# Delta-rule state decay moved to GpSimd, mask setup waits split by consumer, and product-stage weight loads moved to the sync queue

A Trainium2 kernel in raw Bass, reviewed for correctness before it was run.

## The reference

~~~python
import jax, jax.numpy as jnp
from jax import lax
import numpy as np
D_MODEL = 1024
BATCH = 1
SEQ = 2048
DEPTH = 1
CHUNK = 64
Q_BLOCK = 128
PLE_DIM = 256
GDN_HEADS = 4
GDN_DK = 128
GDN_DV = 128
CONV_WIDTH = 4
MLA_HEADS = 4
MLA_NOPE = 128
MLA_ROPE = 64
MLA_V = 128
Q_LORA = 384
KV_LORA = 256
ROPE_THETA = 10000.0
D_FF = -(-(8 * D_MODEL) // (3 * 256)) * 256
GDN_QK = GDN_HEADS * GDN_DK
GDN_VW = GDN_HEADS * GDN_DV
MIX_WIDTH = GDN_VW + MLA_HEADS * MLA_V
IN_SIZES = (GDN_QK, GDN_QK, GDN_VW, GDN_VW, GDN_HEADS, GDN_HEADS, Q_LORA, KV_LORA, MLA_ROPE)
IN_SPLITS = tuple(int(v) for v in np.cumsum(IN_SIZES)[:-1])
IN_WIDTH = int(sum(IN_SIZES))
ALPHA = (2.0 * DEPTH) ** 0.25
BETA = (8.0 * DEPTH) ** -0.25
LN_EPS = 1e-5
RMS_EPS = 1e-6
kernel_name = 'hymba_gdn_mla_deepnorm_ple_trunk'
def layer_norm(x, g, b):
    xf = x.astype(jnp.float32)
    mu = jnp.mean(xf, -1, keepdims=True)
    var = jnp.mean(jnp.square(xf - mu), -1, keepdims=True)
    return ((xf - mu) * lax.rsqrt(var + LN_EPS) * g + b).astype(x.dtype)
def rms_norm(x, g):
    xf = x.astype(jnp.float32)
    return (xf * lax.rsqrt(jnp.mean(xf * xf, -1, keepdims=True) + RMS_EPS) * g).astype(x.dtype)
def l2_norm(x):
    xf = x.astype(jnp.float32)
    return xf * lax.rsqrt(jnp.sum(xf * xf, -1, keepdims=True) + RMS_EPS)
def rope_tables(positions):
    inv_freq = ROPE_THETA ** (-jnp.arange(0, MLA_ROPE, 2, dtype=jnp.float32) / MLA_ROPE)
    ang = positions.astype(jnp.float32)[..., None] * inv_freq
    return jnp.cos(ang), jnp.sin(ang)
def apply_rope(x, cos, sin):
    x1, x2 = jnp.split(x.astype(jnp.float32), 2, axis=-1)
    return jnp.concatenate([x1 * cos - x2 * sin, x2 * cos + x1 * sin], -1).astype(x.dtype)
def causal_dwconv(x, w):
    return lax.conv_general_dilated(
        x, w[:, None, :].astype(x.dtype), window_strides=(1,),
        padding=[(CONV_WIDTH - 1, 0)], dimension_numbers=('NWC', 'WIO', 'NWC'),
        feature_group_count=x.shape[-1])
def gated_delta_rule(q, k, v, g, beta):
    B, S, H, DK = q.shape
    DV = v.shape[-1]
    N = S // CHUNK
    f32 = jnp.float32
    def chunks(t):
        t = t.astype(f32).reshape((B, N, CHUNK, H) + t.shape[3:])
        return jnp.moveaxis(t, (1, 3), (0, 2))
    q = chunks(q) * DK ** -0.5
    k = chunks(k)
    v = chunks(v)
    beta = chunks(beta)
    g = jnp.cumsum(chunks(g), axis=-1)
    tri_incl = jnp.tril(jnp.ones((CHUNK, CHUNK), bool))
    tri_strict = jnp.tril(jnp.ones((CHUNK, CHUNK), bool), -1)
    decay = jnp.exp(jnp.where(tri_incl, g[..., :, None] - g[..., None, :], -jnp.inf))
    k_beta = k * beta[..., None]
    lower = jnp.where(tri_strict, jnp.einsum('nbhid,nbhjd->nbhij', k_beta, k) * decay, 0.0)
    rhs = jnp.concatenate([v * beta[..., None], k_beta * jnp.exp(g)[..., None]], -1)
    sol = lax.linalg.triangular_solve(lower + jnp.eye(CHUNK, dtype=f32), rhs,
                                      left_side=True, lower=True, unit_diagonal=True)
    u, w = sol[..., :DV], sol[..., DV:]
    attn = jnp.where(tri_incl, jnp.einsum('nbhid,nbhjd->nbhij', q, k) * decay, 0.0)
    g_last = g[..., -1]
    q_dec = q * jnp.exp(g)[..., None]
    k_dec = k * jnp.exp(g_last[..., None] - g)[..., None]
    def step(state, xs):
        q_c, k_c, u_c, w_c, attn_c, gl = xs
        v_new = u_c - jnp.einsum('bhck,bhkv->bhcv', w_c, state)
        o = jnp.einsum('bhck,bhkv->bhcv', q_c, state) + jnp.einsum('bhij,bhjv->bhiv', attn_c, v_new)
        state = state * jnp.exp(gl)[..., None, None] + jnp.einsum('bhck,bhcv->bhkv', k_c, v_new)
        return state, o
    s0 = jnp.zeros((B, H, DK, DV), f32)
    _, o = lax.scan(step, s0, (q_dec, k_dec, u, w, attn, g_last))
    return jnp.moveaxis(o, (0, 2), (1, 3)).reshape(B, S, H, DV)
def mla_attention(q_nope, q_rope, k_nope, k_rope, v):
    S = q_nope.shape[1]
    scale = (MLA_NOPE + MLA_ROPE) ** -0.5
    frame_chunk = jnp.arange(S) // CHUNK
    outs = []
    for blk in range(S // Q_BLOCK):
        q0, q1 = blk * Q_BLOCK, (blk + 1) * Q_BLOCK
        s = (jnp.einsum('bqhd,bkhd->bhqk', q_nope[:, q0:q1], k_nope[:, :q1])
             + jnp.einsum('bqhd,bkd->bhqk', q_rope[:, q0:q1], k_rope[:, :q1])).astype(jnp.float32) * scale
        mask = frame_chunk[None, :q1] <= frame_chunk[q0:q1, None]
        prob = jax.nn.softmax(jnp.where(mask, s, -jnp.inf), axis=-1).astype(v.dtype)
        outs.append(jnp.einsum('bhqk,bkhd->bqhd', prob, v[:, :q1]))
    return jnp.concatenate(outs, axis=1)
def hybrid_layer(x, p_i, cos, sin, w_in, conv_w, a_log, dt_bias, gdn_norm_g, q_norm_g,
                 w_uq, kv_norm_g, w_ukv, w_out, ln1_g, ln1_b, w_gate_up, w_down,
                 ln2_g, ln2_b, w_ple, w_ple_gate):
    B, S, _ = x.shape
    h = x @ w_in
    q, k, v, z, b, a, c_q, c_kv, k_r = jnp.split(h, IN_SPLITS, axis=-1)
    qkv = jax.nn.silu(causal_dwconv(jnp.concatenate([q, k, v], -1), conv_w))
    q, k, v = jnp.split(qkv, [GDN_QK, 2 * GDN_QK], axis=-1)
    q = l2_norm(q.reshape(B, S, GDN_HEADS, GDN_DK))
    k = l2_norm(k.reshape(B, S, GDN_HEADS, GDN_DK))
    v = v.reshape(B, S, GDN_HEADS, GDN_DV)
    beta = jax.nn.sigmoid(b.astype(jnp.float32))
    g = -jnp.exp(a_log.astype(jnp.float32)) * jax.nn.softplus(a.astype(jnp.float32) + dt_bias)
    o_gdn = gated_delta_rule(q, k, v, g, beta)
    o_gdn = rms_norm(o_gdn, gdn_norm_g) * jax.nn.silu(z.reshape(B, S, GDN_HEADS, GDN_DV).astype(jnp.float32))
    qm = (rms_norm(c_q, q_norm_g) @ w_uq).reshape(B, S, MLA_HEADS, MLA_NOPE + MLA_ROPE)
    q_nope, q_rope = jnp.split(qm, [MLA_NOPE], axis=-1)
    q_rope = apply_rope(q_rope, cos[:, :, None, :], sin[:, :, None, :])
    kv = (rms_norm(c_kv, kv_norm_g) @ w_ukv).reshape(B, S, MLA_HEADS, MLA_NOPE + MLA_V)
    k_nope, v_m = jnp.split(kv, [MLA_NOPE], axis=-1)
    k_rope = apply_rope(k_r, cos, sin)
    o_mla = mla_attention(q_nope, q_rope, k_nope, k_rope, v_m)
    mix = jnp.concatenate([o_gdn.reshape(B, S, GDN_VW).astype(x.dtype),
                           o_mla.reshape(B, S, MLA_HEADS * MLA_V)], axis=-1) @ w_out
    x = layer_norm(ALPHA * x + mix, ln1_g, ln1_b)
    gate, up = jnp.split(x @ w_gate_up, 2, axis=-1)
    x = layer_norm(ALPHA * x + (jax.nn.silu(gate) * up) @ w_down, ln2_g, ln2_b)
    return x + jax.nn.sigmoid(x @ w_ple_gate) * (p_i @ w_ple)
def setup_inputs(seed: int = 0) -> dict:
    key = jax.random.key(seed)
    ks = jax.random.split(key, 24)
    f32 = jnp.float32
    nrm = lambda k, shape, scale: jax.random.normal(k, shape, f32) * scale
    x = jax.random.normal(ks[0], (BATCH, SEQ, D_MODEL), f32)
    p = jax.random.normal(ks[1], (DEPTH, BATCH, SEQ, PLE_DIM), f32)
    offset = jax.random.randint(ks[2], (BATCH, 1), 0, 64) * CHUNK
    positions = (offset + jnp.arange(SEQ, dtype=jnp.int32)[None, :]).astype(jnp.int32)
    dt = jnp.exp(jax.random.uniform(ks[3], (DEPTH, GDN_HEADS), f32) * (np.log(0.1) - np.log(1e-3)) + np.log(1e-3))
    return {
        'x': x,
        'p': p,
        'positions': positions,
        'w_in': nrm(ks[4], (DEPTH, D_MODEL, IN_WIDTH), D_MODEL ** -0.5),
        'conv_w': nrm(ks[5], (DEPTH, CONV_WIDTH, 2 * GDN_QK + GDN_VW), CONV_WIDTH ** -0.5),
        'a_log': jnp.log(jax.random.uniform(ks[6], (DEPTH, GDN_HEADS), f32, 1.0, 16.0)),
        'dt_bias': dt + jnp.log(-jnp.expm1(-dt)),
        'gdn_norm_g': 1.0 + nrm(ks[7], (DEPTH, GDN_DV), 0.1),
        'q_norm_g': 1.0 + nrm(ks[8], (DEPTH, Q_LORA), 0.1),
        'w_uq': nrm(ks[9], (DEPTH, Q_LORA, MLA_HEADS * (MLA_NOPE + MLA_ROPE)), Q_LORA ** -0.5),
        'kv_norm_g': 1.0 + nrm(ks[10], (DEPTH, KV_LORA), 0.1),
        'w_ukv': nrm(ks[11], (DEPTH, KV_LORA, MLA_HEADS * (MLA_NOPE + MLA_V)), KV_LORA ** -0.5),
        'w_out': nrm(ks[12], (DEPTH, MIX_WIDTH, D_MODEL), MIX_WIDTH ** -0.5 * BETA),
        'ln1_g': 1.0 + nrm(ks[13], (DEPTH, D_MODEL), 0.1),
        'ln1_b': nrm(ks[14], (DEPTH, D_MODEL), 0.02),
        'w_gate_up': nrm(ks[15], (DEPTH, D_MODEL, 2 * D_FF), D_MODEL ** -0.5),
        'w_down': nrm(ks[16], (DEPTH, D_FF, D_MODEL), D_FF ** -0.5 * BETA),
        'ln2_g': 1.0 + nrm(ks[17], (DEPTH, D_MODEL), 0.1),
        'ln2_b': nrm(ks[18], (DEPTH, D_MODEL), 0.02),
        'w_ple': nrm(ks[19], (DEPTH, PLE_DIM, D_MODEL), PLE_DIM ** -0.5),
        'w_ple_gate': nrm(ks[20], (DEPTH, D_MODEL, D_MODEL), D_MODEL ** -0.5),
    }
def reference(x, p, positions, w_in, conv_w, a_log, dt_bias, gdn_norm_g, q_norm_g, w_uq,
              kv_norm_g, w_ukv, w_out, ln1_g, ln1_b, w_gate_up, w_down, ln2_g, ln2_b,
              w_ple, w_ple_gate):
    cos, sin = rope_tables(positions)
    for i in range(DEPTH):
        x = hybrid_layer(x, p[i], cos, sin, w_in[i], conv_w[i], a_log[i], dt_bias[i],
                         gdn_norm_g[i], q_norm_g[i], w_uq[i], kv_norm_g[i], w_ukv[i],
                         w_out[i], ln1_g[i], ln1_b[i], w_gate_up[i], w_down[i],
                         ln2_g[i], ln2_b[i], w_ple[i], w_ple_gate[i])
    return x
_drawn_inputs = setup_inputs
def setup_inputs(seed=0):
    import zlib
    import numpy as np
    out = dict(_drawn_inputs(seed))
    spreads = {}
    factors = {'gdn_norm_g': 8.158, 'q_norm_g': 8.0, 'kv_norm_g': 8.0, 'ln1_b': 3.067, 'ln2_b': 3.242}
    for name, (base, spread) in spreads.items():
        noise = np.random.default_rng([zlib.crc32(name.encode()), seed]).standard_normal(out[name].shape)
        drawn = base * np.exp(spread * noise) if base else spread * noise
        out[name] = __import__('jax').numpy.asarray(drawn.astype(out[name].dtype))
    for name, factor in factors.items():
        out[name] = (out[name] * factor).astype(out[name].dtype)
    return out
~~~

## The kernel before

This version passed the check below.

Parts that the change does not touch are left out, as marked.

~~~python
from contextlib import ExitStack
import numpy as np
import concourse.bass as bass
from concourse import mybir
F32 = mybir.dt.float32
F32R = mybir.dt.float32r
I32 = mybir.dt.int32
ACT = mybir.ActivationFunctionType
ALU = mybir.AluOpType
AX = mybir.AxisListType
P = 128
D_MODEL = 1024
SEQ = 2048
CHUNK = 64
PLE_DIM = 256
HEADS = 4
ROPE = 64
Q_LORA = 384
KV_LORA = 256
D_FF = 2816
CONV_WIDTH = 4
ROPE_THETA = 10000.0
ALPHA = 2.0 ** 0.25
LN_EPS = 1e-5
RMS_EPS = 1e-6
NTOK = 512
BLOCKS = SEQ // NTOK
TILES = SEQ // P
KD = D_MODEL // P
KQ = Q_LORA // P
KC = KV_LORA // P
FT = D_FF // P
T_Q, T_K, T_V, T_Z = 0, HEADS, 2 * HEADS, 3 * HEADS
T_CQ = 4 * HEADS
T_CKV = T_CQ + KQ
T_KR = T_CKV + KC
N_IN = T_KR + 1
class Scope:
# ... lines 39 to 41 left out
    def sb(self, name, shape, dt=F32):
        return self.ctx.enter_context(self.nc.sbuf_tensor(f"{self.stage}_{name}", shape, dt))
    def ps(self, name, shape):
        return self.ctx.enter_context(self.nc.psum_tensor(f"{self.stage}_{name}", shape, F32))
    def sem(self, name):
        self.sems.append(self.nc.alloc_semaphore(f"{self.stage}_{name}"))
# ... lines 48 to 214 left out
def latents(nc, hT, positions, inv_freq, w_uq, w_ukv, gains, made, tables):
    NG = 14
    SCALE = float(P + ROPE) ** -0.5
    G_QN, G_KN, G_V = 2, 6, 10
    RING = 5
    MAGIC = 1.5 * 2.0 ** 23
# ... lines 221 to 223 left out
    PI_IN = 3.1415925
    with ExitStack() as ctx:
        s = Scope(nc, ctx, "lat")
        NQ = 2 * P + HEADS * P
        KL = KQ + KC
        NKV = 2 * HEADS * P
# ... lines 230 to 284 left out
        STEPS = 19
        FREQS = ROPE // 2
        ROTATE = (8, 10, 12)
# ... lines 288 to 290 left out
        def _(sp):
# ... lines 292 to 302 left out
            for t in range(BLOCKS):
                sp.dma_start(pos[t * FREQS:(t + 1) * FREQS], positions[tok[t]].partition_broadcast(FREQS)).then_inc(pos_loaded, 16)
            sp.dma_start(uq_raw, w_uq).then_inc(uq_loaded, 16)
            sp.dma_start(ukv_raw, w_ukv).then_inc(ukv_loaded, 16)
# ... lines 307 to 336 left out
        def _(pool):
# ... lines 338 to 342 left out
            for n, half in enumerate(range(0, P, ROPE)):
# ... lines 344 to 347 left out
                pool.affine_select(out=view, in_=view, compare_op=ALU.not_equal, fill=1.0, base=-half,
                                   pattern=[[-1, ROPE // 2]], channel_multiplier=1).then_inc(consts, 1)
            pool.wait_ge(small_loaded, 32)
            pool.wait_ge(pos_loaded, 16 * BLOCKS)
            steps = [
# ... lines 353 to 370 left out
        def _(pe):
# ... lines 372 to 404 left out
            def swap(t, g):
# ... lines 406 to 412 left out
                src = raw_r[:, g] if g < 2 else kr[:, t % 2]
                pe.matmul(turn_ps[0:rows], turn[0:rows, 0:rows], src, start=True, stop=True).then_inc(turned, 1)
            sums(0)
            pe.wait_ge(uq_ready, 1)
# ... lines 417 to 425 left out
        def _(act):
# ... lines 427 to 431 left out
            def roots(t):
# ... lines 433 to 435 left out
                for c, width in enumerate((Q_LORA, KV_LORA)):
                    act.activation(var[:, c], ssq_ps[:, c], ACT.Identity, scale=1.0 / width, bias=eps[:, 0:1]).then_inc(var_done, 1)
                act.wait_ge(var_done, 2 * t + 2)
                act.preload_act_table_set("natural_log_exp_and_others")
# ... lines 440 to 442 left out
            def angles():
# ... lines 444 to 446 left out
                act.wait_ge(abs_done, 1)
                act.activation(packed[:, 1], packed[:, 1], ACT.Sin, scale=-1.0, bias=half_pi[:, 0:1]).then_inc(packed_done, 1)
            def high(t):
                if t >= 2:
# ... lines 451 to 479 left out
        def _(dve):
# ... lines 481 to 517 left out
            ukv_dve()
            dve.wait_ge(small_loaded, 32)
            norm(0)
            low(0)
# ... lines 522 to 529 left out
def delta_rule(nc, hT, a_log, dt_bias, norm_g, mixT, blocks_L, blocks_U):
    BASE = 16
    NB = P // BASE
    LEVELS = (16, 32)
    NL = len(LEVELS)
    BETA, GCUM, BETA_G, K_DEC, GATE = range(5)
    with ExitStack() as ctx:
# ... lines 537 to 567 left out
        L = s.sb("L", [P, 3, HEADS, P])
# ... lines 569 to 572 left out
        Z = s.sb("Z", [P, HEADS, P])
        U = s.sb("U", [P, 2, HEADS, P])
        T = s.sb("T", [P, HEADS, P])
        attnT = s.sb("attnT", [P, 4, HEADS, P])
        wT = s.sb("wT", [P, 2, HEADS, P])
        u = s.sb("u", [P, 2, HEADS, P])
        qdT = s.sb("qdT", [P, 4, HEADS, P])
        S = s.sb("S", [P, 2, HEADS, P])
        vnew = s.sb("vnew", [P, HEADS, P])
        osq = s.sb("osq", [P, HEADS, P])
        ossq = s.sb("ossq", [P, HEADS])
        orn = s.sb("orn", [P, 4, HEADS])
        on = s.sb("on", [P, HEADS, P])
        mix = s.sb("mix", [P, 2, HEADS, P])
        b0, b1, b2, b3, solve0, solve1, step_ps, o_ps = [s.ps(f"b{n}", [P, HEADS, P]) for n in range(8)]
# ... lines 588 to 602 left out
        L_stored, inv_step, inv_stored = (s.sem(n) for n in ("L_stored", "inv_step", "inv_stored"))
        blk_loaded, u_loaded, stored = ([s.sem(f"{n}{b}") for b in range(2)] for n in ("blk_loaded", "u_loaded", "stored"))
        u_done = s.sem("u_done")
        t_copied, zp_done, z_done, yp_done, u_step, wu_done, wu_copied = (
            [s.sem(f"{n}{g}") for g in range(2)] for n in
            ("t_copied", "zp_done", "z_done", "yp_done", "u_step", "wu_done", "wu_copied"))
        ws_done, v_done, kv_done, s_done, o_done = (s.sem(n) for n in ("ws_done", "v_done", "kv_done", "s_done", "o_done"))
        ossq_done, olog_done, oroot_done, onewton = (s.sem(n) for n in ("ossq_done", "olog_done", "oroot_done", "onewton"))
        on_done, oT_done, mix_done = (s.sem(n) for n in ("on_done", "oT_done", "mix_done"))
        block = ctx.enter_context(nc.Block())
        PAIR = [slice(0, 2), slice(2, 4)]
        solve_ps = [solve0, solve1]
        N_MASKS = 3 + 2 + 2 * NL + 2 + 1
        PRE_GATE = 13
        INV = 1 + 2 * (BASE - 2)
# ... lines 618 to 625 left out
        def twice(ap):
            return ap.unsqueeze(1).broadcast_to([P, 2, P])
        def steps(first=None, base=None, solve=None, advance=None):
            for r in range(TILES + 3):
                m, e, n, t = (x if 0 <= x < TILES else None for x in (r, r - 1, r - 2, r - 3))
                yield m, e, n, t
        @block.sync
        def _(sp):
            def load(t):
                src = hT[T_Q:T_Z, :, P * t:P * t + P].rearrange("a p t -> p a t")
                sp.dma_start(qkv[:, t % 3], src).then_inc(loaded[t % 3], 16)
# ... lines 637 to 639 left out
            sp.dma_start(ba_raw[:], hT[T_KR, ROPE:ROPE + 2 * HEADS, :]).then_inc(ba_loaded, 16)
            sp.dma_start(bias[:], dt_bias.partition_broadcast(P)).then_inc(small_loaded, 16)
            sp.dma_start(rate[:], a_log.partition_broadcast(P)).then_inc(small_loaded, 16)
            sp.dma_start(gnorm[:], norm_g).then_inc(small_loaded, 16)
            for t in range(3):
                load(t)
# ... lines 646 to 679 left out
        def _(pool):
            n_put = [0]
            def put(out, in_, op, fill, base, pattern, mult):
                if n_put[0]:
                    pool.wait_ge(mask_sem, n_put[0])
                pool.affine_select(out=out, in_=in_, compare_op=op, fill=fill, base=base, pattern=pattern,
                                   channel_multiplier=mult).then_inc(mask_sem, 1)
                n_put[0] += 1
            pool.memset(ident[:], 0.0).then_inc(const_sem, 1)
            pool.memset(ones[:], 1.0).then_inc(const_sem, 1)
            pool.memset(eps_l2[:], RMS_EPS).then_inc(const_sem, 1)
            pool.memset(corner[:], 0.0).then_inc(const_sem, 1)
            pool.memset(ident_b[:], 0.0).then_inc(const_sem, 1)
            pool.wait_ge(const_sem, 5)
            put(ident[:], ident[:], ALU.not_equal, 1.0, 0, [[-1, P]], 1)
            halves = lambda ap: ap.rearrange("p (c f) -> p c f", c=2)
            put(halves(chunk[:]), halves(ones[:]), ALU.is_ge, 0.0, 0, [[-CHUNK, 2], [0, CHUNK]], 1)
            put(halves(chunk[:]), halves(chunk[:]), ALU.is_ge, 0.0, CHUNK - 1, [[CHUNK, 2], [0, CHUNK]], -1)
            put(upto[:], chunk[:], ALU.is_ge, 0.0, 0, [[1, P]], -1)
            put(below[:], chunk[:], ALU.is_gt, 0.0, 0, [[-1, P]], 1)
            for l, size in enumerate(LEVELS):
# ... lines 701 to 706 left out
            put(by_block(diag[:]), by_block(diag[:]), ALU.is_ge, 0.0, BASE - 1, [[BASE, NB], [0, BASE]], -1)
            put(ident_b[:], ident_b[:], ALU.not_equal, 1.0, 0, [[1, BASE], [-1, BASE]], 0)
            assert n_put[0] == N_MASKS
            def sums(m):
                reached(pool, turned_done, m - 1)
                pool.tensor_tensor(cums[:, m % 2], each(upto[:]), heads(of(m, GATE)), ALU.mult).then_inc(cums_done, 1)
            def substitute(e):
                b, n = e % 2, INV * e
                pool.wait_ge(blk_loaded[b], 16 * HEADS * (e // 2 + 1))
                reached(pool, inv_stored, 16 * (e - 1))
                low = blk[:, b].rearrange("p i j -> p j i")
                pool.tensor_tensor(inv[:, b], ident_b[:], low, ALU.subtract).then_inc(inv_step, 1)
                for k in range(1, BASE - 1):
                    shape = [HEADS * NB, k, BASE - 1 - k]
                    by = blk[:, b, k + 1:, k].unsqueeze(1).broadcast_to(shape)
                    row = inv[:, b, 0:k, k:k + 1].broadcast_to(shape)
                    to = part[:, 0:shape[1] * shape[2]].rearrange("p (j i) -> p j i", j=k)
                    rest = inv[:, b, 0:k, k + 1:]
                    pool.wait_ge(inv_step, n + 2 * k - 1)
                    pool.tensor_tensor(to, by, row, ALU.mult).then_inc(inv_step, 1)
# ... lines 727 to 735 left out
                pool.wait_ge(made_done, 3 * (m + 1))
                pool.tensor_tensor(dec[:, 0], dec[:, 0], heads(made[:, m % 2, 2]), ALU.mult).then_inc(masked, 1)
            def decayed(m):
                pool.wait_ge(eg_done, m + 1)
                reached(pool, o_done, 2 * (m - 3))
                pool.tensor_tensor(qdT[:, m % 4], qkv[:, m % 3, 0:HEADS], eg[:, m % 4], ALU.mult).then_inc(qd_done, 1)
            pool.wait_ge(pre, PRE_GATE + 1)
            for m, e, n, t in steps():
                if m is not None:
                    sums(m)
                if e is not None:
                    substitute(e)
                if m is not None:
                    decayed(m)
                    masks(m)
        @block.tensor
        def _(pe):
            def transposes(out, src, n0):
                for h in range(HEADS):
                    last = pe.transpose(out[:, h], src[:, n0 + h], ident[:])
                return last
            def pre_scalars():
                pe.wait_ge(mask_sem, N_MASKS)
                pe.wait_ge(ba_loaded, 16)
                for t in range(TILES):
                    last = pe.transpose(b0[:].rearrange("p h f -> p (h f)")[:, 8 * t:8 * t + 8],
                                        ba_raw[:, t * P:(t + 1) * P], ident[0:8, 0:8])
                last.then_inc(pre, 1)
                pe.wait_ge(pre, PRE_GATE)
                pe.matmul(b1[:, 0, 0:64], upto[:], soft[:, 2].rearrange("p t h -> p (t h)"), start=True, stop=True)
                pe.matmul(b2[:, 0, 0:64], chunk[:], soft[:, 2].rearrange("p t h -> p (t h)"), start=True, stop=True).then_inc(pre, 1)
                pe.wait_ge(pre, PRE_GATE + 6)
            def p_turn(m):
                pe.wait_ge(loaded[m % 3], 16 * (m // 3 + 1))
                reached(pe, kbg_done, m)
                reached(pe, kdec_done, m)
# ... lines 772 to 774 left out
            def p_turn_v(m):
# ... lines 776 to 780 left out
                pe.matmul(b3[:].rearrange("p h f -> p (h f)"), ones[:], cums[:, m % 2].rearrange("p h f -> p (h f)"),
                          start=True, stop=True).then_inc(turned_done, 1)
            def p_gram_k(m):
                pe.wait_ge(ssq_done, m + 1)
                for h in range(HEADS):
                    pe.matmul(b0[:, h], qkv[:, m % 3, HEADS + h], qkv[:, m % 3, HEADS + h], start=True, stop=True)
            def p_gram_q(m):
                pe.wait_ge(eg_done, m + 1)
                pe.wait_ge(dif_done, m + 1)
                for h in range(HEADS):
# ... lines 791 to 822 left out
            def a_ws(t, c):
                lo, hi = CHUNK * c, CHUNK * (c + 1)
                pe.wait_ge(s_done, 2 * t + c + 1)
                for h in range(HEADS):
                    if c == 0 and h % 2 == 0:
                        pe.wait_ge(wu_copied[h // 2], 2 * t + 2)
                    last = pe.matmul(step_ps[lo:hi, h], wT[:, t % 2, h, lo:hi], S[:, c, h], start=True, stop=True)
                last.then_inc(ws_done, 1)
            def a_kv(t, c):
                lo, hi = CHUNK * c, CHUNK * (c + 1)
                pe.wait_ge(v_done, 2 * t + c + 1)
                for h in range(HEADS):
                    last = pe.matmul(step_ps[:, h], kdec[lo:hi, t % 4, h], vnew[lo:hi, h], start=True, stop=True)
                last.then_inc(kv_done, 1)
            def a_o(t, c):
                lo, hi = CHUNK * c, CHUNK * (c + 1)
# ... lines 839 to 843 left out
                for h in range(HEADS):
                    last = pe.matmul(o_ps[lo:hi, h], attnT[lo:hi, t % 4, h, lo:hi], vnew[lo:hi, h], start=False, stop=True,
                                     skip_group_check=True)
                last.then_inc(o_done, 1)
            def a_out(t, m):
                pe.wait_ge(on_done, t + 1)
# ... lines 850 to 888 left out
        def _(act):
            def pre_scalars():
                act.preload_act_table_set("natural_log_exp_and_others")
                act.wait_ge(small_loaded, 48)
                act.wait_ge(pre, 1)
                act.activation(ba[:].rearrange("p t c -> p (t c)"), b0[:, 0, :], ACT.Copy).then_inc(pre, 1)
# ... lines 895 to 899 left out
                act.wait_ge(pre, 6)
                act.activation(soft[:, 1], soft[:, 1], ACT.Ln, bias=1.0).then_inc(pre, 1)
                act.activation(ba[:, :, 0:HEADS], ba[:, :, 0:HEADS], ACT.Exp, scale=-1.0).then_inc(pre, 1)
                act.wait_ge(pre, PRE_GATE + 1)
# ... lines 904 to 915 left out
            def p_roots(m):
                act.wait_ge(ssq_done, m + 1)
                act.activation(rn[:, 0], ssq[:], ACT.Ln, bias=eps_l2[:, 0:1]).then_inc(log_done, 1)
                act.wait_ge(log_done, m + 1)
                act.activation(rn[:, 1], rn[:, 0], ACT.Exp, scale=-0.5).then_inc(root_done, 1)
            def p_decays(m):
                act.wait_ge(turned_done, m + 1)
                reached(act, s_done, 2 * (m - 3) + 1)
                act.activation(eg[:, m % 4], b3[:], ACT.Exp).then_inc(eg_done, 1)
                reached(act, masked, 3 * (m - 1))
                for h in range(HEADS):
# ... lines 927 to 949 left out
            def a_squares(t):
                act.wait_ge(o_done, 2 * t + 2)
                act.wait_ge(rnq_done, t + 1)
                reached(act, onewton, 5 * t)
# ... lines 954 to 956 left out
            def a_roots(t):
                act.wait_ge(ossq_done, t + 1)
                act.activation(orn[:, 0], ossq[:], ACT.Ln, bias=eps_l2[:, 0:1], scale=1.0 / P).then_inc(olog_done, 1)
                act.wait_ge(olog_done, t + 1)
                act.activation(orn[:, 1], orn[:, 0], ACT.Exp, scale=-0.5).then_inc(oroot_done, 1)
            act.wait_ge(const_sem, 5)
            pre_scalars()
            for m, e, n, t in steps():
# ... lines 965 to 981 left out
        def _(dve):
            def pre_scalars():
                dve.memset(S[:, 0], 0.0).then_inc(s_done, 1)
                dve.wait_ge(pre, 3)
                dve.tensor_tensor(soft[:, 0], ba[:, :, HEADS:], bias[:].unsqueeze(1).broadcast_to([P, TILES, HEADS]),
# ... lines 987 to 990 left out
                dve.scalar_tensor_tensor(soft[:, 2], soft[:, 1], -1.0, rate[:].unsqueeze(1).broadcast_to([P, TILES, HEADS]),
                                         ALU.mult, ALU.mult).then_inc(pre, 1)
                dve.tensor_scalar(ba[:, :, 0:HEADS], ba[:, :, 0:HEADS], 1.0, None, ALU.add).then_inc(pre, 1)
                dve.wait_ge(pre, 11)
                dve.reciprocal(column(BETA), ba[:, :, 0:HEADS]).then_inc(pre, 1)
# ... lines 996 to 1016 left out
            def p_factors(m):
# ... lines 1018 to 1023 left out
                dve.wait_ge(made_done, 3 * m + 2)
                dve.tensor_tensor(to[:, 2:4], pair, to[:, 0].unsqueeze(1).broadcast_to([P, 2, HEADS]), ALU.mult).then_inc(made_done, 1)
                reached(dve, onewton, 5 * (m - 3))
                reached(dve, ossq_done, m - 3)
                dve.tensor_scalar(rnq[:, m % 4], rn[:, 3, 0:HEADS], float(P) ** -0.5, None, ALU.mult).then_inc(rnq_done, 1)
            def p_kbg(m):
                dve.wait_ge(made_done, 3 * m + 3)
# ... lines 1031 to 1040 left out
            def p_attention(m):
                dve.wait_ge(gram_done, m + 1)
                reached(dve, o_done, 2 * (m - 3))
                dve.tensor_tensor(attnT[:, m % 4], b3[:], dec[:, 1], ALU.mult).then_inc(attn_done, 1)
            def spread(e):
                shape = [P, HEADS, NB, BASE]
                dve.wait_ge(u_loaded[e % 2], 16 * (e // 2 + 1))
                for g in range(2):
                    reached(dve, wu_done[g], e - 1)
                dve.tensor_tensor(U[:, e % 2].rearrange("p h (r i) -> p h r i", i=BASE),
                                  u_blk[:, e % 2].unsqueeze(2).broadcast_to(shape),
                                  diag[:].rearrange("p (r i) -> p r i", i=BASE).unsqueeze(1).broadcast_to(shape),
                                  ALU.mult).then_inc(u_done, 1)
# ... lines 1054 to 1062 left out
            def a_v(t, c):
                lo, hi = CHUNK * c, CHUNK * (c + 1)
                dve.wait_ge(ws_done, 2 * t + c + 1)
                for g in range(2):
                    dve.wait_ge(wu_copied[g], 2 * t + 2)
                reached(dve, o_done, 2 * (t - 1) + c + 1)
                dve.tensor_tensor(vnew[lo:hi], u[lo:hi, t % 2], step_ps[lo:hi], ALU.subtract).then_inc(v_done, 1)
            def a_s(t, c):
                dve.wait_ge(kv_done, 2 * t + c + 1)
                dve.wait_ge(eg_done, t + 1)
                reached(dve, o_done, 2 * t + c)
                dve.wait_ge(s_done, 2 * t + c + 1)
                last = CHUNK * (c + 1) - 1
                for h in range(HEADS):
                    op = dve.scalar_tensor_tensor(S[:, 1 - c, h], S[:, c, h], eg[:, t % 4, h, last:last + 1], step_ps[:, h],
                                                  ALU.mult, ALU.add)
                op.then_inc(s_done, 1)
            def a_norm(t):
                dve.wait_ge(oroot_done, t + 1)
                dve.tensor_tensor(orn[:, 2], orn[:, 1], orn[:, 1], ALU.mult).then_inc(onewton, 1)
                dve.tensor_scalar(ossq[:], ossq[:], RMS_EPS * P, -0.5 / P, ALU.add, ALU.mult).then_inc(onewton, 1)
                dve.wait_ge(onewton, 5 * t + 2)
                dve.tensor_tensor(orn[:, 2], orn[:, 2], ossq[:], ALU.mult).then_inc(onewton, 1)
# ... lines 1086 to 1098 left out
            for m, e, n, t in steps():
# ... lines 1100 to 1113 left out
                    p_newton(m)
                    p_factors(m)
                    p_kbg(m)
                if solve:
                    s_z(n, 1)
                    s_u(n, 1)
                if base:
                    spread(e)
                if advance:
                    a_norm(t)
                if first:
                    p_lower(m)
                    p_attention(m)
                if advance:
                    a_gate(t)
def attention(nc, made, mixT):
    QB = 2 * P
    NB = SEQ // QB
    blocks = [(0, j) for j in range(NB)] + [(1, j) for j in reversed(range(NB))]
    N = len(blocks)
# ... lines 1134 to 1137 left out
    PAIRS, GROUPS = pair0[-1], group0[-1]
    ROUNDS = HEADS // 2
    S_RING, T_RING = 4, 3
    RAW = 4
    PIECES = 4 * BLOCKS
    SHARE = (0, 1, 2, 2, 3, 4, 4, 0, 0, 4, 4, 3, 3, 2, 0, 0)
    assert sum(SHARE[:NB]) == sum(SHARE[NB:]) == PIECES
    MASK = -1e30
    with ExitStack() as ctx:
# ... lines 1147 to 1169 left out
        C_EXP, C_TURN, C_LO, C_PV, C_OUT, C_FREE = S_RING, 2, T_RING, T_RING, 1, 2
# ... lines 1171 to 1199 left out
        MANY = len(many)
# ... lines 1201 to 1214 left out
        def _(pool):
            pool.memset(ident[:], 0.0).then_inc(const_sem, 1)
            pool.memset(zero[:], 0.0).then_inc(const_sem, 1)
            pool.memset(kr_hi[0:ROPE].bitcast(F32), 0.0).then_inc(const_sem, 1)
            pool.wait_ge(const_sem, 3)
            pool.affine_select(out=ident[:], in_=ident[:], compare_op=ALU.not_equal, fill=1.0, base=0, pattern=[[-1, P]],
                               channel_multiplier=1).then_inc(const_sem, 1)
            def split(h, m):
                count, b = PIECES * h + m, h % 2
# ... lines 1224 to 1226 left out
                if kind == 2:
                    pool.tensor_tensor(qr_hi[:], src, zero[:, 0:1].broadcast_to([P, NTOK]), ALU.add).then_inc(pool_hi, 1)
                    pool.wait_ge(pool_hi, count + 1 - PIECES)
                    pool.tensor_tensor(qr[ROPE:, b, ts], src[ROPE:], zero[ROPE:, 0:1].broadcast_to([ROPE, NTOK]),
# ... lines 1231 to 1233 left out
                else:
                    high, low = ((q_hi, q_lo), (k_hi, k_lo), None, (v_hi, v_lo))[kind]
                    high, low = high[:, b, ts], low[:, b, ts]
                    pool.tensor_tensor(high, src, zero[:, 0:1].broadcast_to([P, NTOK]), ALU.add).then_inc(pool_hi, 1)
                pool.wait_ge(pool_hi, count + 1 - PIECES)
                pool.tensor_tensor(low, src, high.bitcast(F32), ALU.subtract).then_inc(taken, 1)
# ... lines 1240 to 1264 left out
        def _(pe):
            def scores(i, n, which):
# ... lines 1267 to 1270 left out
                for tile, g, w, G, _ in score_groups(n, which):
# ... lines 1272 to 1277 left out
                    pe.matmul(acc, q_hi[:, b, qs], k_lo[:, b, ks], start=False, stop=False)
                    pe.matmul(acc, q_hi[:, b, qs], k_hi[:, b, ks], start=False, stop=True).then_inc(score_done, 1)
            def turn(i, n, p):
                j, k = blocks[n][1], pair0[n] + p
# ... lines 1282 to 1307 left out
            pe.wait_ge(kr_done, 3)
            pe.wait_ge(const_sem, 4)
            pe.sem_inc(turned, C_TURN)
            pe.sem_inc(pv_done, C_PV)
# ... lines 1312 to 1326 left out
        def _(act):
            def exps(i, n, which):
# ... lines 1329 to 1331 left out
                for tile, g, w, G, _ in score_groups(n, which):
                    act.wait_ge(max_done, GROUPS * i + (G + 1))
                    act.activation(prob[:, pb, tile, NTOK * g:NTOK * g + w], score_ps[:, G % S_RING, 0:w], ACT.Exp,
                                   bias=negm[:, pb, tile, g:g + 1], accum_out=sums[:, pb, tile, g:g + 1]).then_inc(exp_done, 1)
            def factors(i, n):
                if groups[n] > 1:
# ... lines 1338 to 1386 left out
        def _(dve):
            def maxima(i, n, which):
                pb = n % 2
                for tile, g, w, G, last in score_groups(n, which):
                    acc = score_ps[:, G % S_RING, 0:w]
                    dve.wait_ge(score_done, GROUPS * i + (G + 1))
                    if last:
                        dve.memset(acc[0:CHUNK, w - CHUNK:w], MASK).then_inc(diag_done, 1)
                        dve.wait_ge(diag_done, 2 * N * i + (2 * n + tile + 1))
                    dve.tensor_reduce(negm[:, pb, tile, g:g + 1], acc, AX.X, ALU.max, negate=True).then_inc(max_done, 1)
            def scales(i, n, step):
                G, pb, gs, g = group0[n + 1], n % 2, slice(0, groups[n]), groups[n]
# ... lines 1399 to 1500 left out
def feed_in(nc, xT, w_gate_up, hid):
    KH = KD // 2
    HW = KH * P
    NPASS = SEQ // (2 * NTOK)
    PROD = 7
    SUMS = 5
    RING = 3
    SUM_BEFORE = (0, 1, 1, 2, 3, 3, 4)
    IS_SUM = (True, False, True, True, False, True, True)
    SUM_SLOT = {0: 0, 2: 1, 3: 2, 5: 0, 6: 1}
    SUM_FREE = {0: -1, 2: 0, 3: -3, 5: 1, 6: 3}
    POST, POST0 = 8, 16
    STORED0 = 16
    HALF = FT // 2
    with ExitStack() as ctx:
# ... lines 1516 to 1541 left out
        W_RAW = {1: A11, 4: A22}
        W_SUM = {0: (A21, A22, ALU.add), 2: (A11, A22, ALU.add), 3: (A12, A22, ALU.subtract),
                 5: (A11, A12, ALU.add), 6: (A21, A11, ALU.subtract)}
        X_SUM = {1: (B12, B22, ALU.subtract), 2: (B11, B22, ALU.add), 3: (B21, B22, ALU.add),
                 4: (B21, B11, ALU.subtract), 6: (B11, B12, ALU.add)}
        W_PLAIN = ((A11, 3), (A21, 4), (A12, 5), (A22, 6))
        X_PLAIN = ((B11, 0), (B21, 3), (B22, 5), (B12, 6))
        X_ORDER = (1, 2, 3, 4, 6)
        NRAW = 4 * KH
        XP = NRAW + SUMS * KH
        PREP_BEFORE = (("w", 0), ("w", 1), ("x", 1), ("w", 2), ("x", 2))
        PREP_AFTER = (("w", 3), ("w", 4), ("x", 4), ("w", 5), ("w", 6))
# ... lines 1554 to 1635 left out
        def _(pe):
# ... lines 1637 to 1641 left out
            def plain(p):
# ... lines 1643 to 1647 left out
                for j, (n, xm) in enumerate(X_PLAIN):
# ... lines 1649 to 1651 left out
                    for k in range(KH):
                        pe.wait_ge(x_lo_done, x_raw_index(p, j, k) + 1)
                        for acc, a in zip(tops, ((A11, A21), (A12, A22))[kh]):
# ... lines 1655 to 1657 left out
                            if closes and k == KH - 1:
                                last.then_inc(product, 4 if acc is c22 else 1)
            def unit(p, i, b):
                u = number(p, i, b)
# ... lines 1662 to 1785 left out
        def _(dve):
# ... lines 1787 to 1886 left out
            for p in range(NPASS):
# ... lines 1888 to 1893 left out
                unit(p, HALF - 1, 1, next_pass(p) if p + 1 < NPASS else lambda n: None)
def hold(eng, begun):
    eng.sem_inc(begun, 1)
def over_tiles(loop, first, tile, last):
# ... lines 1898 to 1905 left out
class TokenProduct:
# ... lines 1907 to 1919 left out
        self.a_used = s.sem("a_used")
    def chunk(self, i, b, c):
        n = self.CH * b + c
        return 2 * self.CH * i + n, n % 2, self.CH * i + n // 2 + 1
    def product_done(self, eng, i, b):
        eng.wait_ge(self.a_used, 2 * self.CH * i + self.CH * (b + 1))
    def load_weights(self, eng):
        for k in range(self.K):
            ring = len(self.w_raw)
            reached(eng, self.w_lo_done, k + 1 - ring)
            eng.dma_start(self.w_raw[k % ring], self.weights[k]).then_inc(self.w_loaded[k % ring], 16)
    def load(self, eng, i, b):
        for c in range(self.CH):
            n, slot, _ = self.chunk(i, b, c)
            src = self.lhs(2 * i + b, 2 * c)
            reached(eng, self.a_lo_done, n - 1)
            eng.dma_start(self.a_raw[:, slot].rearrange("p (k t) -> p k t", k=2), src).then_inc(self.a_loaded[slot], 16)
    def high(self, act, i, b, c, with_weights=False):
        n, slot, loads = self.chunk(i, b, c)
        if with_weights:
# ... lines 1940 to 1945 left out
        act.activation(self.a_hi[:, slot], self.a_raw[:, slot], ACT.Copy).then_inc(self.a_hi_done, 1)
    def low(self, dve, i, b, c, with_weights=False):
        n, slot, _ = self.chunk(i, b, c)
        if with_weights:
# ... lines 1950 to 1973 left out
def project_norm(nc, stage, K, lhs, weights, res, gain, bias, x_out, xT_out):
    with ExitStack() as ctx:
# ... lines 1976 to 1998 left out
        turned, xT_copied = s.sem("turned"), s.sem("xT_copied")
        dve_holds, pool_holds, sp_holds = s.sem("dve_holds"), s.sem("pool_holds"), s.sem("sp_holds")
        block = ctx.enter_context(nc.Block())
        LAST = TILES // 2 - 1
        @block.sync
        def _(sp):
            sp.dma_start(g_all[:], gain.partition_broadcast(P)).then_inc(small_loaded, 16)
            sp.dma_start(b_all[:], bias.partition_broadcast(P)).then_inc(small_loaded, 16)
            def tile(i, b):
                t = 2 * i + b
                tp.load(sp, i, b)
                if isinstance(i, int) and t == 0:
                    sp.wait_ge(tp.w_lo_done, K)
                reached(sp, added, t)
                hold(sp, sp_holds)
                sp.dma_start(old[:], res[bass.ds(P * t, P)]).then_inc(res_loaded, 16)
            tile(0, 0)
            tile(0, 1)
            with sp.Fori(1, TILES // 2) as i:
# ... lines 2018 to 2020 left out
        def _(pool):
            def finish(i, b):
# ... lines 2023 to 2026 left out
                pool.dma_start(dst, y[:, at]).then_inc(x_stored[at], 16)
            pool.memset(ident[:], 0.0).then_inc(const_sem, 1)
            pool.wait_ge(const_sem, 1)
            pool.affine_select(out=ident[:], in_=ident[:], compare_op=ALU.not_equal, fill=1.0, base=0, pattern=[[-1, P]],
                               channel_multiplier=1).then_inc(const_sem, 1)
            pool.memset(eps[:], LN_EPS).then_inc(const_sem, 1)
            tp.load_weights(pool)
            finish(0, 0)
            with pool.Fori(0, LAST) as i:
                finish(i, 1)
                finish(i, 2)
            finish(LAST, 1)
            for b in range(2):
# ... lines 2040 to 2054 left out
        def _(act):
# ... lines 2056 to 2063 left out
            def deviation(i, b):
                act.wait_ge(mean_done, 2 * i + b + 1)
                act.activation(root[:, 0:1], mean[:, 1:2], ACT.Sqrt, bias=eps[:, 0:1]).then_inc(root_done, 1)
            def tile(i, b):
                for c in range(tp.CH):
# ... lines 2069 to 2075 left out
            act.preload_act_table(ACT.Sqrt)
            act.wait_ge(const_sem, 3)
            over_tiles(act.Fori, lambda i, b: [tp.high(act, i, b, c, True) for c in range(tp.CH)], tile,
                       lambda i, b: [out(i, b - 2), deviation(i, b - 1), out(i, b - 1)])
            act.wait_ge(xT_stored, 16 * TILES)
        @block.vector
        def _(dve):
# ... lines 2083 to 2094 left out
                dve.wait_ge(stats_done, 2 * t + 2)
                hold(dve, dve_holds)
                dve.bn_aggr(mean[:], stats[:].rearrange("p a c -> p (a c)")).then_inc(mean_done, 1)
            def norm(i, b):
                t, at = 2 * i + b, b % 2
                dve.wait_ge(mean_done, t + 1)
                dve.scalar_tensor_tensor(y[:, at], y[:, at], mean[:, 0:1], g_all[:], ALU.subtract, ALU.mult).then_inc(centered, 1)
                dve.wait_ge(root_done, t + 1)
                dve.tensor_scalar(mean[:, 1:2], mean[:, 1:2], LN_EPS, -0.5, ALU.add, ALU.mult).then_inc(newton, 1)
                dve.reciprocal(root[:, 1:2], root[:, 0:1]).then_inc(newton, 1)
                dve.wait_ge(newton, 4 * t + 2)
                dve.scalar_tensor_tensor(root[:, 2:3], root[:, 1:2], mean[:, 1:2], root[:, 1:2], ALU.mult, ALU.mult).then_inc(newton, 1)
                dve.wait_ge(newton, 4 * t + 3)
                dve.scalar_tensor_tensor(rstd, root[:, 2:3], 1.5, root[:, 1:2], ALU.add, ALU.mult).then_inc(newton, 1)
                dve.wait_ge(newton, 4 * t + 4)
                dve.wait_ge(centered, t + 1)
                dve.scalar_tensor_tensor(y[:, at], y[:, at], rstd, b_all[:], ALU.mult, ALU.add).then_inc(y_done, 1)
            def tile(i, b):
                for c in range(tp.CH):
                    tp.low(dve, i, b, c)
                    if c == 0:
                        add(i, b - 1)
                    if c == 1:
                        moments(i, b - 1)
                    if c == 2:
                        norm(i, b - 1)
            dve.wait_ge(small_loaded, 32)
            over_tiles(dve.Fori, lambda i, b: [tp.low(dve, i, b, c, True) for c in range(tp.CH)], tile,
                       lambda i, b: [add(i, b - 1), moments(i, b - 1), norm(i, b - 1)])
def embed(nc, lhs, weights, x, out):
    K = KD + PLE_DIM // P
    with ExitStack() as ctx:
        s = Scope(nc, ctx, "em")
# ... lines 2128 to 2136 left out
        summed = s.sem("summed")
        pool_holds = s.sem("pool_holds")
        stored = [s.sem(f"stored{b}") for b in range(2)]
        block = ctx.enter_context(nc.Block())
        @block.sync
        def _(sp):
            tp.load(sp, 0, 0)
            tp.load(sp, 0, 1)
            with sp.Fori(1, TILES // 2) as i:
                tp.load(sp, i, 0)
                tp.load(sp, i, 1)
        @block.gpsimd
        def _(pool):
# ... lines 2150 to 2156 left out
                dst = out[bass.ds(P * t, P)]
                pool.wait_ge(summed, t + 1)
                hold(pool, pool_holds)
                pool.dma_start(dst, y[:, b]).then_inc(stored[b], 16)
                if more:
                    load_x(t + 2, b)
            tp.load_weights(pool)
            load_x(0, 0)
            load_x(1, 1)
            with pool.Fori(0, TILES // 2 - 1) as i:
                finish(i, 0, True)
                finish(i, 1, True)
            for b in range(2):
# ... lines 2170 to 2221 left out
def rotary_frequencies():
    f = ROPE_THETA ** (-np.arange(0, ROPE, 2) / ROPE)
    return np.tile(f.astype(np.float32), P // (ROPE // 2)).reshape(P, 1)
# ... lines 2225 to 2231 left out
def build(nc, a, out):
    def scratch(name, shape, dt=F32):
        return nc.dram_tensor(f"scratch_{name}", shape, dt, kind="Internal").ap()
# ... lines 2235 to 2266 left out
def kernel(**inputs):
# ... lines 2268 to 2271 left out
    a = {n: nc.dram_tensor(n, v.shape, mybir.dt.from_np(v.dtype), kind="ExternalInput").ap() for n, v in arrays.items()}
    out = nc.dram_tensor("out", [SEQ, D_MODEL], F32, kind="ExternalOutput").ap()
# ... lines 2274 to 2277 left out
~~~

## The change

The recurrent state update in the delta rule is split. GpSimd pre-multiplies the state by its chunk decay into `Sd` while TensorE is still busy, so VectorE only has to add the product in one instruction. TensorE now starts on the identity alone instead of waiting for every mask, and the VectorE `spread` step moves behind the next tile's lower and attention work. In the token-product stages the weight rows are loaded from the sync queue, interleaved with the first tile's activation chunks. The gain and bias rows are loaded after them and waited for at their first use.

~~~diff
--- before.py
+++ after.py
@@ -577,8 +577,9 @@
         wT = s.sb("wT", [P, 2, HEADS, P])
         u = s.sb("u", [P, 2, HEADS, P])
         qdT = s.sb("qdT", [P, 4, HEADS, P])
         S = s.sb("S", [P, 2, HEADS, P])
+        Sd = s.sb("Sd", [P, HEADS, P])
         vnew = s.sb("vnew", [P, HEADS, P])
         osq = s.sb("osq", [P, HEADS, P])
         ossq = s.sb("ossq", [P, HEADS])
         orn = s.sb("orn", [P, 4, HEADS])
@@ -605,9 +606,10 @@
         u_done = s.sem("u_done")
         t_copied, zp_done, z_done, yp_done, u_step, wu_done, wu_copied = (
             [s.sem(f"{n}{g}") for g in range(2)] for n in
             ("t_copied", "zp_done", "z_done", "yp_done", "u_step", "wu_done", "wu_copied"))
-        ws_done, v_done, kv_done, s_done, o_done = (s.sem(n) for n in ("ws_done", "v_done", "kv_done", "s_done", "o_done"))
+        ws_done, v_done, sd_done, kv_done, s_done, o_done = (
+            s.sem(n) for n in ("ws_done", "v_done", "sd_done", "kv_done", "s_done", "o_done"))
         ossq_done, olog_done, oroot_done, onewton = (s.sem(n) for n in ("ossq_done", "olog_done", "oroot_done", "onewton"))
         on_done, oT_done, mix_done = (s.sem(n) for n in ("on_done", "oT_done", "mix_done"))
         block = ctx.enter_context(nc.Block())
         PAIR = [slice(0, 2), slice(2, 4)]
@@ -685,14 +687,15 @@
                 pool.affine_select(out=out, in_=in_, compare_op=op, fill=fill, base=base, pattern=pattern,
                                    channel_multiplier=mult).then_inc(mask_sem, 1)
                 n_put[0] += 1
             pool.memset(ident[:], 0.0).then_inc(const_sem, 1)
+            pool.wait_ge(const_sem, 1)
+            put(ident[:], ident[:], ALU.not_equal, 1.0, 0, [[-1, P]], 1)
             pool.memset(ones[:], 1.0).then_inc(const_sem, 1)
             pool.memset(eps_l2[:], RMS_EPS).then_inc(const_sem, 1)
             pool.memset(corner[:], 0.0).then_inc(const_sem, 1)
             pool.memset(ident_b[:], 0.0).then_inc(const_sem, 1)
             pool.wait_ge(const_sem, 5)
-            put(ident[:], ident[:], ALU.not_equal, 1.0, 0, [[-1, P]], 1)
             halves = lambda ap: ap.rearrange("p (c f) -> p c f", c=2)
             put(halves(chunk[:]), halves(ones[:]), ALU.is_ge, 0.0, 0, [[-CHUNK, 2], [0, CHUNK]], 1)
             put(halves(chunk[:]), halves(chunk[:]), ALU.is_ge, 0.0, CHUNK - 1, [[CHUNK, 2], [0, CHUNK]], -1)
             put(upto[:], chunk[:], ALU.is_ge, 0.0, 0, [[1, P]], -1)
@@ -709,15 +712,23 @@
             assert n_put[0] == N_MASKS
             def sums(m):
                 reached(pool, turned_done, m - 1)
                 pool.tensor_tensor(cums[:, m % 2], each(upto[:]), heads(of(m, GATE)), ALU.mult).then_inc(cums_done, 1)
-            def substitute(e):
+            def decay(t, c):
+                last = CHUNK * (c + 1) - 1
+                pool.wait_ge(eg_done, t + 1)
+                pool.wait_ge(s_done, 2 * t + c + 1)
+                pool.tensor_tensor(Sd[:], S[:, c], eg[:, t % 4, :, last:last + 1].broadcast_to([P, HEADS, P]),
+                                   ALU.mult).then_inc(sd_done, 1)
+            def substitute(e, between):
                 b, n = e % 2, INV * e
                 pool.wait_ge(blk_loaded[b], 16 * HEADS * (e // 2 + 1))
                 reached(pool, inv_stored, 16 * (e - 1))
                 low = blk[:, b].rearrange("p i j -> p j i")
                 pool.tensor_tensor(inv[:, b], ident_b[:], low, ALU.subtract).then_inc(inv_step, 1)
                 for k in range(1, BASE - 1):
+                    if k == 6:
+                        between()
                     shape = [HEADS * NB, k, BASE - 1 - k]
                     by = blk[:, b, k + 1:, k].unsqueeze(1).broadcast_to(shape)
                     row = inv[:, b, 0:k, k:k + 1].broadcast_to(shape)
                     to = part[:, 0:shape[1] * shape[2]].rearrange("p (j i) -> p j i", j=k)
@@ -738,14 +749,21 @@
             def decayed(m):
                 pool.wait_ge(eg_done, m + 1)
                 reached(pool, o_done, 2 * (m - 3))
                 pool.tensor_tensor(qdT[:, m % 4], qkv[:, m % 3, 0:HEADS], eg[:, m % 4], ALU.mult).then_inc(qd_done, 1)
+            pool.wait_ge(mask_sem, N_MASKS)
+            pool.sem_inc(mask_sem, 1)
             pool.wait_ge(pre, PRE_GATE + 1)
             for m, e, n, t in steps():
                 if m is not None:
                     sums(m)
+                if t is not None:
+                    decay(t, 0)
+                between = (lambda: decay(t, 1)) if t is not None else (lambda: None)
                 if e is not None:
-                    substitute(e)
+                    substitute(e, between)
+                else:
+                    between()
                 if m is not None:
                     decayed(m)
                     masks(m)
         @block.tensor
@@ -754,15 +772,16 @@
                 for h in range(HEADS):
                     last = pe.transpose(out[:, h], src[:, n0 + h], ident[:])
                 return last
             def pre_scalars():
-                pe.wait_ge(mask_sem, N_MASKS)
+                pe.wait_ge(mask_sem, 1)
                 pe.wait_ge(ba_loaded, 16)
                 for t in range(TILES):
                     last = pe.transpose(b0[:].rearrange("p h f -> p (h f)")[:, 8 * t:8 * t + 8],
                                         ba_raw[:, t * P:(t + 1) * P], ident[0:8, 0:8])
                 last.then_inc(pre, 1)
                 pe.wait_ge(pre, PRE_GATE)
+                pe.wait_ge(mask_sem, 4)
                 pe.matmul(b1[:, 0, 0:64], upto[:], soft[:, 2].rearrange("p t h -> p (t h)"), start=True, stop=True)
                 pe.matmul(b2[:, 0, 0:64], chunk[:], soft[:, 2].rearrange("p t h -> p (t h)"), start=True, stop=True).then_inc(pre, 1)
                 pe.wait_ge(pre, PRE_GATE + 6)
             def p_turn(m):
@@ -1043,8 +1062,10 @@
                 reached(dve, o_done, 2 * (m - 3))
                 dve.tensor_tensor(attnT[:, m % 4], b3[:], dec[:, 1], ALU.mult).then_inc(attn_done, 1)
             def spread(e):
                 shape = [P, HEADS, NB, BASE]
+                if e == 0:
+                    dve.wait_ge(mask_sem, N_MASKS + 1)
                 dve.wait_ge(u_loaded[e % 2], 16 * (e // 2 + 1))
                 for g in range(2):
                     reached(dve, wu_done[g], e - 1)
                 dve.tensor_tensor(U[:, e % 2].rearrange("p h (r i) -> p h r i", i=BASE),
@@ -1068,16 +1089,11 @@
                 reached(dve, o_done, 2 * (t - 1) + c + 1)
                 dve.tensor_tensor(vnew[lo:hi], u[lo:hi, t % 2], step_ps[lo:hi], ALU.subtract).then_inc(v_done, 1)
             def a_s(t, c):
                 dve.wait_ge(kv_done, 2 * t + c + 1)
-                dve.wait_ge(eg_done, t + 1)
                 reached(dve, o_done, 2 * t + c)
-                dve.wait_ge(s_done, 2 * t + c + 1)
-                last = CHUNK * (c + 1) - 1
-                for h in range(HEADS):
-                    op = dve.scalar_tensor_tensor(S[:, 1 - c, h], S[:, c, h], eg[:, t % 4, h, last:last + 1], step_ps[:, h],
-                                                  ALU.mult, ALU.add)
-                op.then_inc(s_done, 1)
+                dve.wait_ge(sd_done, 2 * t + c + 1)
+                dve.tensor_tensor(S[:, 1 - c], Sd[:], step_ps[:], ALU.add).then_inc(s_done, 1)
             def a_norm(t):
                 dve.wait_ge(oroot_done, t + 1)
                 dve.tensor_tensor(orn[:, 2], orn[:, 1], orn[:, 1], ALU.mult).then_inc(onewton, 1)
                 dve.tensor_scalar(ossq[:], ossq[:], RMS_EPS * P, -0.5 / P, ALU.add, ALU.mult).then_inc(onewton, 1)
@@ -1116,15 +1132,15 @@
                     p_kbg(m)
                 if solve:
                     s_z(n, 1)
                     s_u(n, 1)
-                if base:
-                    spread(e)
                 if advance:
                     a_norm(t)
                 if first:
                     p_lower(m)
                     p_attention(m)
+                if base:
+                    spread(e)
                 if advance:
                     a_gate(t)
 def attention(nc, made, mixT):
     QB = 2 * P
@@ -1922,15 +1938,17 @@
         n = self.CH * b + c
         return 2 * self.CH * i + n, n % 2, self.CH * i + n // 2 + 1
     def product_done(self, eng, i, b):
         eng.wait_ge(self.a_used, 2 * self.CH * i + self.CH * (b + 1))
-    def load_weights(self, eng):
-        for k in range(self.K):
+    def load_weights(self, eng, c):
+        for k in (2 * c, 2 * c + 1):
             ring = len(self.w_raw)
             reached(eng, self.w_lo_done, k + 1 - ring)
             eng.dma_start(self.w_raw[k % ring], self.weights[k]).then_inc(self.w_loaded[k % ring], 16)
-    def load(self, eng, i, b):
+    def load(self, eng, i, b, with_weights=False):
         for c in range(self.CH):
+            if with_weights:
+                self.load_weights(eng, c)
             n, slot, _ = self.chunk(i, b, c)
             src = self.lhs(2 * i + b, 2 * c)
             reached(eng, self.a_lo_done, n - 1)
             eng.dma_start(self.a_raw[:, slot].rearrange("p (k t) -> p k t", k=2), src).then_inc(self.a_loaded[slot], 16)
@@ -2001,14 +2019,14 @@
         block = ctx.enter_context(nc.Block())
         LAST = TILES // 2 - 1
         @block.sync
         def _(sp):
-            sp.dma_start(g_all[:], gain.partition_broadcast(P)).then_inc(small_loaded, 16)
-            sp.dma_start(b_all[:], bias.partition_broadcast(P)).then_inc(small_loaded, 16)
             def tile(i, b):
                 t = 2 * i + b
-                tp.load(sp, i, b)
+                tp.load(sp, i, b, isinstance(i, int) and t == 0)
                 if isinstance(i, int) and t == 0:
+                    sp.dma_start(g_all[:], gain.partition_broadcast(P)).then_inc(small_loaded, 16)
+                    sp.dma_start(b_all[:], bias.partition_broadcast(P)).then_inc(small_loaded, 16)
                     sp.wait_ge(tp.w_lo_done, K)
                 reached(sp, added, t)
                 hold(sp, sp_holds)
                 sp.dma_start(old[:], res[bass.ds(P * t, P)]).then_inc(res_loaded, 16)
@@ -2029,9 +2047,8 @@
             pool.wait_ge(const_sem, 1)
             pool.affine_select(out=ident[:], in_=ident[:], compare_op=ALU.not_equal, fill=1.0, base=0, pattern=[[-1, P]],
                                channel_multiplier=1).then_inc(const_sem, 1)
             pool.memset(eps[:], LN_EPS).then_inc(const_sem, 1)
-            tp.load_weights(pool)
             finish(0, 0)
             with pool.Fori(0, LAST) as i:
                 finish(i, 1)
                 finish(i, 2)
@@ -2097,8 +2114,10 @@
                 dve.bn_aggr(mean[:], stats[:].rearrange("p a c -> p (a c)")).then_inc(mean_done, 1)
             def norm(i, b):
                 t, at = 2 * i + b, b % 2
                 dve.wait_ge(mean_done, t + 1)
+                if isinstance(i, int) and t == 0:
+                    dve.wait_ge(small_loaded, 32)
                 dve.scalar_tensor_tensor(y[:, at], y[:, at], mean[:, 0:1], g_all[:], ALU.subtract, ALU.mult).then_inc(centered, 1)
                 dve.wait_ge(root_done, t + 1)
                 dve.tensor_scalar(mean[:, 1:2], mean[:, 1:2], LN_EPS, -0.5, ALU.add, ALU.mult).then_inc(newton, 1)
                 dve.reciprocal(root[:, 1:2], root[:, 0:1]).then_inc(newton, 1)
@@ -2117,9 +2136,8 @@
                     if c == 1:
                         moments(i, b - 1)
                     if c == 2:
                         norm(i, b - 1)
-            dve.wait_ge(small_loaded, 32)
             over_tiles(dve.Fori, lambda i, b: [tp.low(dve, i, b, c, True) for c in range(tp.CH)], tile,
                        lambda i, b: [add(i, b - 1), moments(i, b - 1), norm(i, b - 1)])
 def embed(nc, lhs, weights, x, out):
     K = KD + PLE_DIM // P
@@ -2139,9 +2157,9 @@
         stored = [s.sem(f"stored{b}") for b in range(2)]
         block = ctx.enter_context(nc.Block())
         @block.sync
         def _(sp):
-            tp.load(sp, 0, 0)
+            tp.load(sp, 0, 0, True)
             tp.load(sp, 0, 1)
             with sp.Fori(1, TILES // 2) as i:
                 tp.load(sp, i, 0)
                 tp.load(sp, i, 1)
@@ -2159,9 +2177,8 @@
                 hold(pool, pool_holds)
                 pool.dma_start(dst, y[:, b]).then_inc(stored[b], 16)
                 if more:
                     load_x(t + 2, b)
-            tp.load_weights(pool)
             load_x(0, 0)
             load_x(1, 1)
             with pool.Fori(0, TILES // 2 - 1) as i:
                 finish(i, 0, True)
~~~

## The check

The check is the build for the chip, then a run in the instruction-level simulator with its race detector on. The run must end, and the outputs must be finite and agree with the reference within bounds. The ways it can end:

A. it passes
B. a data race: two accesses to the same memory (SBUF, PSUM or DRAM) that nothing orders, a PSUM bank conflict among them
C. a semaphore race: a wait that different increments can meet, or an increment or clear that is not ordered with a wait and can change what the wait sees
D. deadlock or hang: instructions wait on each other for ever, whether the build finds the cycle, the simulator stops, or the run times out
E. NaN or inf turns up in an output or on the way
F. wrong values: finite, but they differ from the reference by more than the check allows
G. a read of memory that was never written or still holds another tile's data, or an access out of bounds
H. the build refuses the kernel: no space, an operand or instruction that the hardware rules do not allow, or a check of the builder such as low-precision accumulation
I. the chip stops the program with an error

## The review, before the run

**`Sd` and `S`.** `Sd` is a single buffer.
- GpSimd writes it in `decay(t, c)` after `pool.wait_ge(s_done, 2 * t + c + 1)`. The start-up memset gives `s_done` 1, and `a_s(t, c)` brings it to 2t+c+2. So the write for (t, 1) waits for 2t+2, which is `a_s(t, 0)` having read the old contents. The write for (t+1, 0) waits for 2t+3, which is `a_s(t, 1)`.
- VectorE reads `Sd` after `sd_done` 2t+c+1, one increment per decay.
- `a_s` lost its own `s_done` and `eg_done` waits. Both return through `sd_done`, because GpSimd made those waits first.
- The overwrite of `S[:, 1 - c]` is still held by `reached(dve, o_done, 2 * t + c)`. The previous decay's read of that half is covered by `sd_done`.

**`eg` ring of 4.** ScalarE rewrites slot m%4 after `s_done` 2(m-3)+1, which is `a_s(m-4, 1)`. That instruction waited for both decays of tile m-4. Safe.

**Shapes and numerics.** `eg[:, t % 4, :, last:last + 1]` is [P, HEADS, 1], broadcast over the last axis. The add has one SBUF and one PSUM input, and GpSimd touches only SBUF. The fp32 multiply and add are the same as before. `Sd` costs 2 KiB per partition.

**Deadlock in the delta rule (least trusted place).** `decay(t, 1)` sits at k == 6 inside `substitute(e)`, so `a_s(t, 1)` now depends on `blk_loaded` for tile e = t+2.
- `decay(t, 0)` comes before that wait and needs the previous round's `a_s` and `eg_done` t+1, which comes from an earlier round. `a_s(t, 0)` can therefore finish and release `decay(t, 1)`.
- The sync queue order is left out. In the old code `spread(e)`, which needed the whole substitution and its reload, already stood before `a_norm(t)` and `p_lower(m)`. Sync operations that wait on those later results must therefore already come after the block loads.
- A qkv reload that waited for `decayed(m)` before the block load would also have hung before.
- The last rounds have e None and t valid, and `else: between()` supplies the second decay. k = 6 is reached exactly once in range(1, 14 + 1).

**`spread` moved later.** Its result is used for n in the next round. `p_lower` and `p_attention` need the gram products and the GpSimd masks, not `u_done(e)`. `U[:, e % 2]` is still guarded by `wu_done`.

**Masks.**
- N_MASKS is 3+2+4+2+1 = 12. The put order is ident 1, chunk 2 and 3, upto 4.
- TensorE waits for 1 before its transposes and for 4 before the `upto` and `chunk` matmuls. Put 2 follows `const_sem` 5, so `ones` is covered as well.
- GpSimd waits for 12 before its own uses.
- VectorE waits for 13 in `spread(0)`, in round 1. The solve steps start in round 2.
- Only GpSimd increments `mask_sem`, and its `sem_inc` follows a wait for 12. No early increment can satisfy a wait.
- `const_sem` 1 can only be met by the `ident` memset, since the other memsets are issued after that wait.

**Weight loads.**
- K is 8, 22 or 10, so pairs `(2 * c, 2 * c + 1)` over CH = 4, 11 or 5 chunks cover every row once.
- Row k waits for `w_lo_done` k+1-ring. With any ring of at least two, this needs only rows of chunks whose weights and activations were issued earlier on the same queue. Chunk c waits for `a_lo_done` c-1, also earlier work. No cycle.
- `old` is still written after `sp.wait_ge(tp.w_lo_done, K)`, so a ring that shares that buffer stays safe.
- In `embed`, the old GpSimd loop waited only for K-ring, so `load_x` could not have relied on it for reuse.

**Gain and bias.** The wait for 32 is now in `norm` under `isinstance(i, int) and t == 0`, so tile 0 must be normalised outside the hardware loop. The body of `over_tiles` is not shown. GpSimd peels `finish(0, 0)` and then pairs tiles (2i+1, 2i+2) for 7 trips. That matches VectorE peeling `tile(0, 1)` and looping from 1, as the sync engine visibly does. Both small loads are issued before the `w_lo_done` wait, so they cannot be blocked by it.

A 0.80, B 0.06, C 0.03, D 0.06, E 0.01, F 0.02, G 0.01, H 0.01, I 0.00

Forecast: A

## The result

The version passed the check. It also gave the right result on a Trainium2 chip.

## Why

The version passed the simulator check with the race detector on and gave the right result on the chip. There is no failing try beside it, so the reasons below come from the code, and the slips named are not run.

**One `Sd` buffer.** The start-up `dve.memset(S[:, 0], 0.0).then_inc(s_done, 1)` brings `s_done` to 1, and `a_s(t, c)` brings it to 2t+c+2. The GpSimd wait `pool.wait_ge(s_done, 2 * t + c + 1)` is therefore met only when the previous `a_s`, or for the first decay the memset, has finished. That single wait makes `S[:, c]` ready and frees `Sd`. VectorE reads `Sd` after `dve.wait_ge(sd_done, 2 * t + c + 1)`, with one increment per decay. With a threshold one lower, GpSimd could overwrite `Sd` under the running add.

**The waits removed from `a_s`.** Its old `eg_done` and `s_done` waits now sit in `decay`, and `sd_done` carries them over. ScalarE refills an `eg` slot after `reached(act, s_done, 2 * (m - 3) + 1)`. Since 2m-5 equals 2(m-4)+1+2, that is the end of `a_s(m-4, 1)`, which had waited for both decays of tile m-4. The write to `S[:, 1 - c]` stays behind `reached(dve, o_done, 2 * t + c)`.

**Cross-engine order in a round.** GpSimd runs `sums(m)`, `decay(t, 0)`, `substitute(e, between)` with `decay(t, 1)` at `k == 6`, then `decayed(m)` and `masks(m)`. On VectorE the printed tail of the round, from `p_newton(m)` to `a_gate(t)`, holds no `a_s`, so both `a_s` calls come earlier in the round. In order:
- `decay(t, 0)` needs the last round's `a_s(t-1, 1)`.
- `a_s(t, 0)` then releases `decay(t, 1)`.
- `substitute(e)` needs the blocks of tile e, whose `p_lower` ran one round earlier.
- VectorE reaches `spread(e)`, which needs the finished substitution, only after its `a_s` calls.

Had `spread(e)` stood ahead of `a_s(t, 0)`, it would have waited for a substitution whose sixth step waited for that same `a_s(t, 0)`, a deadlock.

**Decay counts.** There are 16 + 3 = 19 rounds. Tile t is live in rounds 3 to 18 and e in rounds 1 to 16. Rounds 17 and 18 take the `else: between()` arm, so all 32 decays are issued. Without that arm, `a_s(14, 1)` would have waited for ever.

**Mask and constant semaphores.** TensorE needs the identity first (`pe.wait_ge(mask_sem, 1)`), then `chunk` and `upto`, which are puts 2 to 4. Each put waits for the one before it, so the value 4 means exactly those four. `pool.wait_ge(const_sem, 1)` stands before the other four memsets are issued, so only the identity's memset can meet it. Had `ones` been set above that wait, the wait would have relied on the two memsets finishing in order.

**Weight rows on the sync queue.** Row 2c+1 waits for `w_lo_done` of 2c+2-ring. With a ring of two or more that is at most 2c, which covers only rows of earlier chunks whose activations were already queued. A ring of one would have made row 2c+1 wait for row 2c of the same chunk, ahead of that chunk's activation load.

**Gain and bias.** `tile(0, 1)` calls `norm(0, 0)` at `c == 2`, where `isinstance(i, int) and t == 0` holds if tile 0 is peeled from the loop. If it were not, `small_loaded` would not be waited for before `g_all` and `b_all` are read.

**Operand rules.** The new add takes one input from PSUM, within the limit of one such VectorE input in the Trainium skill, "PSUM — Partial Sum Buffer". `decay` touches SBUF only.

**Not settled.** The ring length, the body of `over_tiles`, the sync and TensorE orders within a round and the exact places of `a_s` among the left-out lines are not visible. Whether the old fused instruction rounded between multiply and add is not shown either. The new form stores the product in fp32 first, and the outputs still agreed.

## On a chip

The chip run gave the right result, but a right result does not exhaust the timings. The Trainium skill, "GPSIMD Engine Reference", says that the eight Q7 cores do not hold each other back between consecutive Pool instructions, so a Pool instruction that reads partitions another core wrote in the preceding one needs a semaphore wait. Whether the simulator models that is not shown; the visible chains at `put` and the `inv_step` steps have waits between their instructions, and `decay` waits on ScalarE and VectorE.

## The review in hindsight

The forecast was right. The step that decided it was the count for `Sd`: "the write for (t, 1) waits for 2t+2, which is `a_s(t, 0)` having read the old contents", together with the `eg` ring traced to `a_s(m-4, 1)`.

The deadlock section picked the place of least trust well, but closed it indirectly, by arguing from where `spread(e)` stood in the old code. It never placed `a_s(t, 0)` against `spread(e)` on VectorE. The printed tail of the round contains no `a_s`, so that order could have been inferred from it, and it is one order that the new dependency needs in order not to close a cycle.

"The fp32 multiply and add are the same as before" went a little further than the code shows: the product now passes through a stored fp32 buffer, and the rounding inside the old fused instruction is not given.

## What to carry to other kernels

When part of an instruction moves to another engine, list the waits that the old instruction held and find each one again, kept in place or behind the new semaphore, including the ring refills that counted on them. When work is slipped into the middle of another engine's long step, write the order of every engine and queue involved for one round and check that whatever needs the long step stands after whatever the slipped work waits for. Check also that the first and last rounds, where the long step is absent, still issue it.
